# A change to a kernel

A Trainium2 kernel in raw Bass. Each change is traced through the code before it is run; then its result is given, and at the end why.

## The inputs

From the reference program:

~~~python
D_MODEL = 1024
BATCH = 1
SEQ = 256
DEPTH = 1
DEC_BATCH = 1
DEC_SEQ = 1024
PAST_LEN = 128
N_META = 16
RWKV_HEADS = 8
RWKV_HEAD_DIM = 64
RWKV_WIDTH = RWKV_HEADS * RWKV_HEAD_DIM
DIFF_HEADS = 4
DIFF_QK_DIM = 64
DIFF_V_DIM = 2 * DIFF_QK_DIM
DIFF_WIDTH = DIFF_HEADS * DIFF_V_DIM
MIX_WIDTH = RWKV_WIDTH + DIFF_WIDTH
DIFF_QK_WIDTH = DIFF_HEADS * 2 * DIFF_QK_DIM
IN_WIDTH = 3 * RWKV_WIDTH + 2 * DIFF_QK_WIDTH + DIFF_WIDTH
DECAY_LORA = 64
AAA_LORA = 64
GATE_LORA = 160
CONV_WIDTH = 3
ROPE_THETA = 500000.0
ROPE_DIMS = DIFF_QK_DIM // 4
D_FF = -(-8 * D_MODEL // (3 * 256)) * 256
Q_BLOCK = 128
NORM_EPS = 1e-6
GN_EPS = 64e-5
DECAY_SCALE = math.exp(-0.5)
kernel_name = "hymba_rwkv7_diffattn_encoder"
~~~

The reference program's inputs, by name, type and shape:

~~~text
x_prompt: float32 [1, 256, 1024]
x_sample: float32 [1, 1024, 1024]
meta_tokens: float32 [16, 1024]
ln1_g: float32 [1, 1024]
w_in: float32 [1, 1024, 3072]
conv_rkv: float32 [1, 3, 1536]
mix_w: float32 [1, 2, 1024]
mix_a: float32 [1, 2, 1024]
mix_g: float32 [1, 1024]
decay_w0: float32 [1, 2, 512]
decay_w1: float32 [1, 2, 1024, 64]
decay_w2: float32 [1, 2, 64, 512]
aaa_a0: float32 [1, 2, 512]
aaa_a1: float32 [1, 2, 1024, 64]
aaa_a2: float32 [1, 2, 64, 512]
gate_g1: float32 [1, 1024, 160]
gate_g2: float32 [1, 160, 512]
k_k: float32 [1, 512]
k_a: float32 [1, 512]
r_k: float32 [1, 8, 64]
lnx_g: float32 [1, 512]
lnx_b: float32 [1, 512]
q_norm_g: float32 [1, 64]
k_norm_g: float32 [1, 64]
diff_lambdas: float32 [1, 4, 64]
subln_g: float32 [1, 128]
w_out: float32 [1, 1024, 1024]
ln2_g: float32 [1, 1024]
w_gate: float32 [1, 1024, 2816]
w_up: float32 [1, 1024, 2816]
w_down: float32 [1, 2816, 1024]
~~~

## The kernel

This version passes the check below. Parts that the changes do not touch are left out, as marked.

~~~python
import math
from contextlib import ExitStack
import numpy as np
import concourse.bass as bass
from concourse import mybir
from concourse.alu_op_type import AluOpType as ALU
F32 = mybir.dt.float32
F32R = mybir.dt.float32r
ACT = mybir.ActivationFunctionType
AX_X = mybir.AxisListType.X
ds = bass.ds
P = 128
D = 1024
META = 16
LEN_A, LEN_B = META + 256, META + 1024
TOK = LEN_A + LEN_B
KT = D // P
# ... lines 18 to 22 left out
CH = 64
CH_A, CH_B = -(-LEN_A // CH), -(-LEN_B // CH)
CHUNKS = CH_A + CH_B
PAD_B = CH_A * CH
PTOK = CHUNKS * CH
TT = -(-TOK // P)
RW = 512
FT = RW // P
HEADS = 4
# ... lines 32 to 37 left out
BLK = 32
GS = 4
NG = -(-CHUNKS // GS)
UNITS = GS * 2 * FT
EACH = 2 * FT
# ... lines 43 to 47 left out
VRUNS = [(0, 2, P), (2, 3, LEN_A % P), (3, 11, P), (11, 12, LEN_B % P)]
PCOLS = {}
_at = 0
# ... lines 51 to 56 left out
def shape_constants():
# ... lines 58 to 74 left out
        before = s[:, None] < t[None, :] if d == 0 else s[:, None] > t[None, :]
# ... lines 76 to 80 left out
    swap = np.zeros((P, P), np.float32)
# ... lines 82 to 89 left out
    cos, sin = np.ones((P, TOK), np.float32), np.zeros((P, TOK), np.float32)
# ... lines 91 to 102 left out
SCOLS, _at = {}, 0
for _name, _a in SMALL.items():
    SCOLS[_name] = (_at, _a.shape[1])
    _at += _a.shape[1]
NSMALL = _at
SMALL_ARRAY = np.concatenate(list(SMALL.values()), axis=1)
SCRATCH_KIND = "Internal"
PRIMED = 2
AHEAD_M = 2
class Ctx(ExitStack):
    def __init__(self, nc, stage):
        super().__init__()
        self.nc, self.stage, self.sems = nc, stage, []
    def sb(self, name, shape, dtype=F32):
# ... lines 117 to 122 stand in the diff
    def lend(self, sems):
        self.sems = [own for own in self.sems if all(own is not sem for sem in sems)]
        return sems
    def reset(self):
        self.nc.clear_and_free_semaphores(self.sems)
        self.nc.all_engine_barrier()
        self.sems = []
    def prime(self, eng, done=()):
        done = dict(done)
        for i, sem in enumerate(self.sems):
            eng.sem_inc(sem, PRIMED + done.get(i, 0))
    def place(self, sem):
        return [i for i, own in enumerate(self.sems) if own is sem][0]
class Chain:
    def __init__(self, eng, sem, base=0):
        self.eng, self.sem, self.base, self.n = eng, sem, base, 0
    def __call__(self, ins):
        self.n += 1
        ins.then_inc(self.sem, 1)
        self.eng.wait_ge(self.sem, PRIMED + self.base + self.n)
# ... lines 143 to 148 left out
        last = nc.tensor.matmul(out[:, w * head.shape[1]:(w + 1) * head.shape[1]], squares[:, w * P:(w + 1) * P], head,
                                start=True, stop=True)
    return last
def spread(nc, out, values, ident, tokens):
    for w in range(-(-tokens // P)):
        tn = min(P, tokens - w * P)
        last = nc.tensor.matmul(out[:, w * P:w * P + tn], values[:, w * P:(w + 1) * P], ident[:, 0:tn],
                                start=True, stop=True)
# ... lines 157 to 164 left out
def norm_project(nc, g):
# ... lines 166 to 168 left out
    with Ctx(nc, "pj") as c:
        packed = [c.sb(f"packed{s}", (P, KT, P)) for s in range(2)]
        w = [[c.sb(f"w{s}{part}", (P, KT, P), F32R) for part in ("high", "rest")] for s in range(2)]
        raw = [c.sb(f"raw{s}", (P, TOK)) for s in range(2)]
        mixed = [c.sb(f"mixed{s}", (P, TOK)) for s in range(2)]
        own = g.early[:, 0:4 * D].rearrange("p (s d) -> p s d", d=D)
        ident = g.ident
        ss, mean, rms, rstd = (c.sb(n, (P, TT)) for n in ("ss", "mean", "rms", "rstd"))
# ... lines 177 to 186 left out
        scaled, turned, taken, high, rest = (c.sem(n) for n in ("scaled", "turned", "taken", "high", "rest"))
        looped = list(c.sems)
# ... lines 189 to 198 left out
        with nc.Block() as block:
            @block.sync
            def _(sp):
                def load_x(t):
                    if t >= len(places):
                        sp.wait_ge(turned, PRIMED + 2 * (t - len(places) + LENT + 1))
# ... lines 205 to 218 left out
                sp.dma_start(ident[:, :], g.small_of("ident")).then_inc(ident_in, 16)
# ... lines 220 to 237 left out
            def _(pe):
                def turn(t):
                    pe.wait_ge(scaled, PRIMED + t + 1)
                    for b in range(2):
                        if t:
                            pe.wait_ge(taken, PRIMED + 2 * t + b - 1)
                        for k in range(KT // 2):
                            at = (b * KT // 2 + k) * P
# ... lines 246 to 278 left out
            def _(act):
# ... lines 280 to 282 left out
                def root(t):
                    act.wait_ge(averaged, PRIMED + t + 1)
                    nc.scalar.activation(rms[:, t:t + 1], mean[:, t:t + 1], ACT.Sqrt).then_inc(rooted, 1)
# ... lines 286 to 288 left out
                def high_part(t):
                    act.wait_ge(taken, PRIMED + 2 * t + 2)
                    at = slice(t * P, (t + 1) * P)
# ... lines 292 to 322 left out
            def _(dve):
# ... lines 324 to 334 left out
                def remainder(t):
                    dve.wait_ge(high, PRIMED + t + 1)
                    at = slice(t * P, (t + 1) * P)
# ... lines 338 to 380 left out
def lora_in(nc, g):
    SLOTS = 12
# ... lines 383 to 386 left out
    with Ctx(nc, "lo") as c:
# ... lines 388 to 398 left out
        loaded, factors, edges, summed = c.sem("loaded"), c.sem("factors"), c.sem("edges"), c.sem("summed")
# ... lines 400 to 406 left out
        with nc.Block() as block:
# ... lines 408 to 440 left out
            def _(dve):
# ... lines 442 to 445 left out
                nc.vector.tensor_copy(near[:, :, LEN_A - 1:LEN_A + 1], x[:, :, LEN_A - 2:LEN_A + 2:3]).then_inc(edges, 1)
                nc.vector.tensor_copy(near[:, :, 0:TOK:TOK - 1], x[:, :, 1:TOK - 1:TOK - 3]).then_inc(edges, 1)
                dve.wait_ge(factors, 2)
                dve.wait_ge(edges, 2)
                for j, (turn, k, name, d) in enumerate(ITEMS):
# ... lines 451 to 456 left out
                    at = mixed[j % SLOTS][:, :]
# ... lines 458 to 467 left out
            def _(pe):
# ... lines 469 to 506 left out
                pe.wait_ge(loaded, 16)
# ... lines 508 to 515 left out
            def _(act):
# ... lines 517 to 525 left out
                def keep(turn, parts, kept=copied):
# ... lines 527 to 534 left out
                    last.then_inc(kept, 1)
# ... lines 536 to 550 left out
                    weigh(j)
                keep(1, both(0, acc))
# ... lines 553 to 558 stand in the diff
        r, k, v = [g.r_first, c.sb("r1", (P, PTOK))], [g.k_first, c.sb("k1", (P, PTOK))], slots("v")
        w2 = [g.w2_first, c.sb("w21", (P, 2, P))]
        heads, head_sum, ident, first, keep = g.heads, g.head_sum, g.ident, g.first_sb, g.keep_sb
# ... lines 562 to 566 left out
        tot = c.sb("tot", (P, 2, CHUNKS))
        st = c.sb("st", (P, 2, 2 * TT))
        sx = [c.sb(f"sx{d}", (P, CHUNKS, 4, CH)) for d in range(2)]
        psa, psb, psq = c.ps("psa", (P, 3 * 512)), c.ps("psb", (P, 3 * 512)), c.ps("psq")
        zeroed, fixed = c.sem("zeroed"), c.sem("fixed")
        kr_in, v_in = ([c.sem(f"{n}{s}") for s in range(2)] for n in ("kr_in", "v_in"))
        squared, sums, floored, rooted, inverted, rows, spreads, normed = (
            c.sem(n) for n in ("squared", "sums", "floored", "rooted", "inverted", "rows", "spreads", "normed"))
        w_prod, a_prod, sig_w, sig_a, affine = (c.sem(n) for n in ("w_prod", "a_prod", "sig_w", "sig_a", "affine"))
        scanned, mirrored, sums_read, exped, ready = (c.sem(n) for n in ("scanned", "mirrored", "sums_read", "exped", "ready"))
        kd_ready, av_ready, kd_added, kd_summed, bonus_prod, bonus = (
# ... lines 578 to 583 stand in the diff
        KR, V = 80, 32
        PARTS = (slice(0, CHUNKS // 2), slice(CHUNKS // 2, CHUNKS))
        def kr_loaded(eng, f):
            if f:
                eng.wait_ge(kr_in[f % 2], KR * ((f + 1) // 2))
        c.callback(c.reset)
        with nc.Block() as block:
            @block.sync
            def _(sp):
                def load_kr(f):
# ... lines 594 to 597 left out
                    for n, t in ((1, k), (0, r)):
                        for a, ln, p in SEQS:
                            row = (n * FT + f) * P
                            sp.dma_start(t[s][:, p:p + ln], g.proj[row:row + P, a:a + ln]).then_inc(kr_in[s], 16)
                def load_v(f):
                    s = f % 2
                    for a, ln, p in SEQS:
                        row = (2 * FT + f) * P
                        sp.dma_start(v[s][:, p:p + ln], g.proj[row:row + P, a:a + ln]).then_inc(v_in[s], 16)
                def store_bonus(f):
                    sp.wait_ge(bonus, f + 1)
                    sp.dma_start(g.bonus[f * P:(f + 1) * P, :], bon[:, :]).then_inc(bonus_stored, 16)
                sp.wait_ge(zeroed, 5)
# ... lines 611 to 616 stand in the diff
                        if f + 1 < FT:
                            load_v(f + 1)
                    for d in both:
                        if (f, d) != (FT - 1, 1):
                            sp.wait_ge(ready, 2 * f + d + 1)
                            sp.dma_start(g.sx[d, f], sx[d][:, :, :, :].rearrange("p c x t -> p (c x t)")).then_inc(sx_stored[d], 16)
# ... lines 623 to 625 left out
                for i, chunks in enumerate(PARTS):
                    sp.wait_ge(ready, 2 * FT + i)
# ... lines 628 to 633 stand in the diff
                nc.gpsimd.memset(chunked(ex[0])[:, :, 0:1], 1.0).then_inc(zeroed, 1)
                for t in (k[1], r[1], *v):
# ... lines 636 to 641 stand in the diff
                    for lo in range(0, PTOK, 512):
                        hi = min(lo + 512, PTOK)
                        last = nc.tensor.matmul(ps[:, lo:hi], lhsT, rhs[:, lo:hi], start=True, stop=True)
                    last.then_inc(sem, 1)
                def for_w(f, d):
# ... lines 647 to 649 left out
                    elif f >= 2:
# ... lines 651 to 663 left out
                def spread_norms(f):
# ... lines 665 to 668 left out
                    spread(nc, psa, q, ident, PTOK).then_inc(spreads, 1)
# ... lines 670 to 693 left out
            def _(act):
# ... lines 695 to 699 left out
                def root(f):
                    act.wait_ge(floored, f + 1)
                    nc.scalar.activation(st[:, 0, :], st[:, 0, :], ACT.Sqrt).then_inc(rooted, 1)
                def to_rows(f):
                    act.wait_ge(inverted, f + 1)
                    nc.scalar.copy(q[:, :].rearrange("p (a b) -> p a b", b=HD), by_rows(st[:, 1, :], 2)).then_inc(rows, 1)
# ... lines 706 to 770 left out
            def _(dve):
# ... lines 772 to 800 left out
                def last_operands(f):
                    tt(g.etot[:, 1, f, :], tot[:, 1, :], keep[:, 1, :], ALU.mult)
                    dve.wait_ge(av_ready, 2 * f + 2)
                    for chunks in PARTS:
                        o = lambda x: sx[1][:, chunks, SLOT[1][x], :]
                        of = lambda t: chunked(t)[:, chunks, :]
# ... lines 807 to 862 left out
HALVES = (slice(0, CH), slice(CH, P))
QUADS = tuple(slice(BLK * q, BLK * (q + 1)) for q in range(P // BLK))
QTOK = TOK // len(QUADS)
# ... lines 866 to 870 left out
def substitute(nc, pool, at, inv, tmp, chain):
    PAIR = 2
# ... lines 873 to 877 left out
    for lo in range(0, NG, PAIR):
        grp = slice(lo, lo + PAIR)
        for j in range(BLK - 1):
            rows, cols = BLK - 1 - j, j + 1
            shape = [P, PAIR, rows, cols]
# ... lines 883 to 887 left out
def chunks_and_mix(nc, g):
    LAST, FIRSTS = CHUNKS - 1, CHUNKS // 2
    TILES, PAIRS = FIRSTS, EACH // 2
# ... lines 891 to 902 left out
    with Ctx(nc, "ch") as c:
        masks, same, decay, ident = g.masks, g.same, g.decay, g.turner
# ... lines 905 to 909 left out
        kept = c.sb("kept", (P, EACH, CH))
# ... lines 911 to 914 left out
        two = lambda name: [c.sem(f"{name}{d}") for d in range(2)]
        zeroed = c.sem("zeroed")
        ops_in = [[[c.sem(f"ops_in{d}{x}{s}") for s in range(3)] for x in range(2)] for d in range(2)]
        v_in = [[c.sem(f"v_in{d}{s}") for s in range(3)] for d in range(2)]
# ... lines 919 to 931 left out
        scaled, turned, gated_y, done = c.sem("scaled"), c.sem("turned"), c.sem("gated_y"), c.sem("done")
# ... lines 933 to 939 left out
        CHAN, TOKS = HALVES, HALVES[::-1]
# ... lines 941 to 948 left out
        with nc.Block() as block:
# ... lines 950 to 959 left out
                def load_v(d, n):
                    if n >= 3:
                        sp.wait_ge(s_done[d], n - 2)
                    at = chunk_at(d, n) * FT * CH
                    sp.dma_start(vs[n % 3][TOKS[d], d, :, :].rearrange("p (x f) t -> p x (f t)", x=2),
                                 g.vt_dram[:, at:at + FT * CH].rearrange("(x t) w -> t x w", x=2)).then_inc(v_in[d][n % 3], 16)
# ... lines 966 to 1113 left out
            def _(pool):
# ... lines 1115 to 1157 left out
                for m in range(LATE):
                    pool.wait_ge(gated_y, m + 1)
                    pool.wait_ge(shifted, gates_of(m))
                    for x in range(2):
                        at = TILES - 1 - m + x * (2 * m + 1)
# ... lines 1163 to 1165 left out
            def _(act):
                copy = nc.scalar.copy
# ... lines 1168 to 1211 left out
                def root(b):
                    lo, hi = BATCHES[b]
                    act.wait_ge(floored, b + 1)
                    nc.scalar.activation(st[:, 1, lo:hi, :], st[:, 0, lo:hi, :], ACT.Sqrt).then_inc(rooted, 1)
# ... lines 1216 to 1233 left out
            def _(dve):
# ... lines 1235 to 1253 left out
                def add_y(d, n):
                    dve.wait_ge(s_done[d], n + 1)
                    dve.wait_ge(bst_copied[d], n + 1)
                    if n < FIRSTS:
                        if n >= 2:
                            dve.wait_ge(y_moved[d][n % 2], 16 * (n // 2))
                        to = y_row[n % 2][TOKS[d], :, :]
                    else:
                        to = g.y_last[TOKS[d], n - FIRSTS, :, :]
                    tt(flat(to), to_state[d][TOKS[d], :], flat(bst[d][n % 2][TOKS[d], :, :]), ALU.add).then_inc(y_added[d], 1)
# ... lines 1264 to 1298 left out
                def shift(i):
                    k, lo, hi = GATES[i]
                    dve.wait_ge(gates, i + 1)
                    at = g.bon[:, k, lo:hi]
                    nc.vector.scalar_tensor_tensor(out=at, in0=at, scalar=par("lnx_b", k), in1=gate[i % 4][:, 0:hi - lo],
                                                   op0=ALU.add, op1=ALU.mult).then_inc(shifted, 1)
                def with_gate(m):
                    dve.wait_ge(turned, m + 1)
# ... lines 1307 to 1335 left out
                for m in range(LATE, TILES):
                    dve.wait_ge(gated_y, m + 1)
                    at = two_chunks(m)
                    tt(z[:, :, at, :], z[:, :, at, :], bonus[:, :, at, :], ALU.add).then_inc(done_late, 1)
# ... lines 1340 to 1358 stand in the diff
        room = g.vt[:, :, :, :].rearrange("p h w t -> p (h w t)")
        WIDTH = 2 * FT * 2 * CH
        ab = [[room[:, (2 * s + d) * WIDTH:(2 * s + d + 1) * WIDTH].rearrange("p (n f x t) -> p n f x t", n=2, f=FT, t=CH)
               for d in range(2)] for s in range(SLOTS)]
        psn, banks = c.ps("psn", (P, 3 * 512)), c.ps("banks", (P, BANKS * 512))
# ... lines 1364 to 1371 stand in the diff
            [c.sem(f"{n}{s}") for s in range(2)] for n in ("loaded", "swp_in", "v_in", "below_stored", "v_stored"))
# ... lines 1373 to 1384 stand in the diff
            def _(sp):
                def load_raw(t):
                    if t >= 2:
                        sp.wait_ge(cosed, t - 1)
                        sp.wait_ge(squared, t - 1)
                    row = (3 * FT + t) * P
                    sp.dma_start(raw[t % 2][:, :], g.proj[row:row + P, :]).then_inc(loaded[t % 2], 16)
                def load_swapped(t):
# ... lines 1393 to 1395 left out
                    for lo in (0, HD):
                        for to, of in ((lo, lo + 8), (lo + 8, lo)):
                            sp.dma_start(swp[t % 2][to:to + 8, :], g.proj[row + of:row + of + 8, :]).then_inc(swp_in[t % 2], 16)
                def load_ab(m):
                    if m >= SLOTS:
                        sp.wait_ge(products, 2 * (m - SLOTS) + 2)
                    for n in (2 * m, 2 * m + 1):
                        for d in range(2):
                            lo = (chunk_at(d, n) * 4 + AB_AT) * CH
# ... lines 1405 to 1412 stand in the diff
                def store_below(grp):
                    sp.wait_ge(kept, last_of(grp))
                    for q in (1, 3):
                        sp.dma_start(g.below[q // 2, :, grp], below[grp % 2][QUADS[q], :, :].rearrange("p a b -> p (a b)")
                                     ).then_inc(below_stored[grp % 2], 16)
                def load_heads(h):
                    row = (5 * FT + h) * P
                    sp.dma_start(head_rows[h][:, 0:TOK], g.proj[row:row + P, :]).then_inc(heads_in[h], 16)
                def store_v(r):
                    sp.wait_ge(v_copied, r + 1)
# ... lines 1423 to 1438 stand in the diff
                m = SLOTS
                for t in range(TILES):
                    if t + 2 < TILES:
                        load_raw(t + 2)
                        load_swapped(t + 2)
                    while m < PAIRS_N and 2 * (m - SLOTS) + 2 <= 3 * t + 2:
                        load_ab(m)
                        m += 1
# ... lines 1447 to 1456 stand in the diff
                        sp.wait_ge(squared, t + 1)
                        load_heads(2 * i)
                        sp.wait_ge(sums, t + 1)
# ... lines 1460 to 1468 stand in the diff
                                  for sem in sems]
            @block.gpsimd
            def _(pool):
# ... lines 1472 to 1480 stand in the diff
                    pe.wait_ge(squared, t + 1)
                    if t:
                        pe.wait_ge(meaned, t)
                    for q, quad in enumerate(QUADS):
                        last = nc.tensor.matmul(psq[quad, 0:QTOK], mean[:, :], sq[t % 2][:, q * QTOK:(q + 1) * QTOK], start=True, stop=True)
# ... lines 1486 to 1491 stand in the diff
                        q = lo // QTOK
                        last = nc.tensor.matmul(psn[:, lo:hi], heads[:, q * P:(q + 1) * P], rows[t % 2][:, lo - q * QTOK:hi - q * QTOK],
                                                start=True, stop=True)
                    last.then_inc(spreads, 1)
                def part(n):
                    m, x = n // 2, n % 2
                    pe.wait_ge(ab_in[m % SLOTS], 64 * (m // SLOTS + 1))
                    if n >= BANKS:
                        pe.wait_ge(kept, n - BANKS + 1)
                    bank = banks[:, n % BANKS * 512:(n % BANKS + 1) * 512]
                    for u in range(2 * FT):
                        for d in range(2):
                            left, right = (ab[m % SLOTS][d][HALVES[x], u // FT, u % FT, i, :] for i in range(2))
                            last = nc.tensor.matmul(bank[HALVES[d], u * CH:(u + 1) * CH], left, right, start=True, stop=True)
# ... lines 1506 to 1519 stand in the diff
                        at, f = q // FT * CH, q % FT
# ... lines 1521 to 1529 stand in the diff
                    part(3 * t + 1)
                    sum_up(t + 1)
# ... lines 1532 to 1549 stand in the diff
                def root(t):
                    act.wait_ge(inverted, t + 1)
                    if t >= 2:
                        act.wait_ge(spreads, t - 1)
                    nc.scalar.activation(rows[t % 2][:, :], st[t % 2][:, :], ACT.Sqrt).then_inc(rooted, 1)
                def keep(n):
                    grp = n // GS
                    act.wait_ge(products, n + 1)
                    if n % GS == 0 and grp >= 2:
                        act.wait_ge(turned, grp - 1)
                        act.wait_ge(below_stored[grp % 2], 32 * (grp // 2))
                    got = banks[:, n % BANKS * 512:(n % BANKS + 1) * 512].rearrange("p (u t) -> p u t", t=CH)
                    to = slice(n % GS * 2 * FT, (n % GS + 1) * 2 * FT)
                    for q, quad in enumerate(QUADS):
                        lo = q % 2 * BLK
                        nc.scalar.copy(diag[grp % 2][quad, to, :], got[quad, :, lo:lo + BLK])
                    for q in (1, 3):
                        last = nc.scalar.copy(below[grp % 2][QUADS[q], to, :], got[QUADS[q], :, 0:BLK])
                    last.then_inc(kept, 1)
                def keep_v(r):
                    lo, hi, _at, _n = RANGES[r]
                    act.wait_ge(v_turned, r + 1)
                    if r >= 2:
                        act.wait_ge(v_stored[r % 2], 16 * (r // 2))
# ... lines 1574 to 1581 stand in the diff
                    if t + 2 < TILES:
                        square(t + 2)
# ... lines 1584 to 1591 stand in the diff
                    dve.wait_ge(sums, t + 1)
                    if t >= 2:
                        dve.wait_ge(rooted, t - 1)
                    nc.vector.tensor_scalar(st[t % 2][:, :], psq[:, 0:QTOK], 1e-6, None, ALU.add).then_inc(meaned, 1)
                    dve.wait_ge(meaned, t + 1)
                    nc.vector.reciprocal(st[t % 2][:, :], st[t % 2][:, :]).then_inc(inverted, 1)
                def with_sin(t):
                    dve.wait_ge(swp_in[t % 2], 64 * (t // 2 + 1))
# ... lines 1600 to 1606 stand in the diff
                    dve.wait_ge(cosed, t + 1)
                    nc.vector.tensor_tensor(rot[t % 2][:, :], nrm[:, :], rot[t % 2][:, :], ALU.add).then_inc(added, 1)
                def scaled(t):
                    dve.wait_ge(added, t + 1)
                    dve.wait_ge(spreads, t + 1)
                    out, scale = (g.qr[:, t, :], HD ** -0.5) if t < HEADS else (g.kr[:, t - HEADS, :], 1.0)
                    nc.vector.scalar_tensor_tensor(out=out, in0=rot[t % 2][:, :], scalar=scale, in1=psn[:, 0:TOK],
                                                   op0=ALU.mult, op1=ALU.mult).then_inc(roped, 1)
# ... lines 1615 to 1630 stand in the diff
                for t in range(TILES):
                    scaled(t)
                    if t + 1 < TILES:
                        with_sin(t + 1)
                        inverse(t + 1)
# ... lines 1636 to 1643 stand in the diff
    for a, ln, _p in SEQS:
        pieces = -(-ln // P)
# ... lines 1646 to 1649 left out
    units = [(h,) + u for h in range(HEADS) for u in units]
    ALL = len(units)
    with Ctx(nc, "at") as c:
        ident = c.sb("ident", (P, P))
        pr = [[c.sb(f"pr{s}{x}", (P, LEN_B)) for x in range(2)] for s in range(2)]
        amT = [c.sb(f"amT{s}", (P, 9, P)) for s in range(2)]
        st = [c.sb(f"st{s}", (P, 2, 4)) for s in range(2)]
        lam = c.sb("lam", (P, 4 * HD))
        lams = c.sb("lams", (P, 4))
        solve_tmp = c.sb("solve_tmp", (P, 2, BLK * BLK // 4))
        inverses = c.sb("inverses", (P, NG, BLK, BLK))
        solve_chain, solved = c.sem("solve_chain"), c.sem("solved")
        pS = [c.ps(f"pS{x}", (P, 3 * 512)) for x in range(2)]
        pT, pO = c.ps("pT"), c.ps("pO")
        ident_in, lam_in, chain, lamb = c.sem("ident_in"), c.sem("lam_in"), c.sem("chain"), c.sem("lamb")
        two = lambda name: [c.sem(f"{name}0"), c.sem(f"{name}1")]
        scores, maxed, exped = two("scores"), two("maxed"), two("exped")
        diffed, outs, ocopied = c.sem("diffed"), c.sem("outs"), c.sem("ocopied")
        turned, act_copied, tail_copied = c.sem("turned"), c.sem("act_copied"), c.sem("tail_copied")
        tiles_of = [[range(0, 4), range(4, 7), range(7, 9)] if u[3] == LEN_B else [range(0, 3)] for u in units]
# ... lines 1670 to 1676 left out
        def copied(eng, k, b):
            if b == 0:
                eng.wait_ge(act_copied, PRIMED + act0[k] + 1)
            else:
                eng.wait_ge(tail_copied, PRIMED + dve0[k] + AFTER[b])
# ... lines 1682 to 1694 left out
        with nc.Block() as block:
            @block.sync
            def _(sp):
                c.prime(sp)
                sp.dma_start(ident[:, :], g.small_of("ident")).then_inc(ident_in, 16)
                sp.dma_start(lam[:, :], g.lambdas.partition_broadcast(P)).then_inc(lam_in, 16)
                sp.wait_ge(solved, PRIMED + 1)
                sp.dma_start(g.inverses, inverses[:, :, :, :].rearrange("p a i j -> p (a i j)")).then_inc(solved, 16)
# ... lines 1703 to 1709 left out
            def _(pe):
# ... lines 1711 to 1722 left out
                def turn(k, b):
# ... lines 1724 to 1731 left out
                    last.then_inc(turned, 1)
# ... lines 1733 to 1757 left out
            def _(act):
# ... lines 1759 to 1763 left out
                def turn_copy(k, b):
                    act.wait_ge(turned, PRIMED + bat0[k] + b + 1)
                    if b == 0:
                        act.wait_ge(outs, PRIMED + k - 1)
                    copy_batch(nc.scalar.copy, k, b).then_inc(act_copied, 1)
# ... lines 1769 to 1826 left out
def attention_out_and_solve_out(nc, g):
    NU = OUT_TILES
    with Ctx(nc, "as") as c:
# ... lines 1830 to 1836 left out
        ident, sg = c.sb("ident", (P, P)), c.sb("sg", (P, 1))
# ... lines 1838 to 1846 left out
        squared, summed, floored, inverted, rooted, scaled, turned, kept = (
# ... lines 1848 to 1853 left out
        with nc.Block() as block:
# ... lines 1855 to 1924 left out
            def _(pe):
# ... lines 1926 to 1937 left out
                def second(grp):
# ... lines 1939 to 1942 left out
                    for u in range(len(steps_of(grp)) * 2 * FT):
                        for d in range(2):
                            q = QUADS[2 * d]
                            one, two = by_row[q, grp, u, :], half[grp % 2][q, u, :]
# ... lines 1947 to 1971 left out
                def root():
                    act.wait_ge(inverted, 1)
                    nc.scalar.activation(st[:, 2, :, :], st[:, 1, :, :], ACT.Sqrt).then_inc(rooted, 1)
# ... lines 1975 to 2008 left out
def out_project(nc, g):
    with Ctx(nc, "op") as c:
        w_high, w_low = (c.sb(n, (P, KT, D), F32R) for n in ("w_high", "w_low"))
        m_high, m_low = ([c.sb(f"{n}{s}", (P, KT, P), F32R) for s in range(2)] for n in ("m_high", "m_low"))
        ident = c.sb("ident", (P, P))
# ... lines 2014 to 2024 left out
        CW = HALF // 2
# ... lines 2026 to 2042 left out
        loaded = [c.sem(f"loaded{s}") for s in range(2)]
        products = [c.sem(f"products{s}") for s in range(2)]
        added, squared, rooted, scaled = c.sem("added"), c.sem("squared"), c.sem("rooted"), c.sem("scaled")
        chain = [c.sem(f"chain{s}") for s in range(2)]
        turned, taken = c.sem("turned"), c.sem("taken")
# ... lines 2048 to 2051 left out
        with nc.Block() as block:
# ... lines 2053 to 2234 left out
            def _(dve):
# ... lines 2236 to 2296 left out
                def hidden(m):
                    rest_up(m + 1, 0)
                    dve.wait_ge(f_silued, PRIMED + m + 1)
                    for n in range(2):
                        dve.wait_ge(f_upped, PRIMED + 2 * m + n + 1)
                        at = cut(g.ff_gate, n * CW, CW)
                        done = nc.vector.tensor_tensor(at, f_up_ps[m][:, n, 0:CW], at, ALU.mult)
# ... lines 2304 to 2314 left out
def ffn(nc, g):
    CW = HALF // 2
# ... lines 2317 to 2319 left out
    with Ctx(nc, "ff") as c:
        hh, hl = (c.sb(n, (P, FFT, HALF), F32R) for n in ("hh", "hl"))
        raw = [cut(g.ff_raw, s * D, D) for s in range(2)]
# ... lines 2323 to 2330 left out
        loaded, cut_high, cut_low, used = (by_slot(n) for n in ("loaded", "cut_high", "cut_low", "used"))
# ... lines 2332 to 2334 left out
        rows = [c.sem(f"rows{t}") for t in range(SPLIT)]
# ... lines 2336 to 2342 left out
        with nc.Block() as block:
            @block.sync
            def _(sp):
                ahead = [(loaded[y], 16 * AHEAD_M + 16) for y in range(2)] + [(sem[y], AHEAD_M + 1) for sem in (cut_high, cut_low) for y in range(2)]
# ... lines 2347 to 2489 left out
            def _(dve):
# ... lines 2491 to 2494 left out
                def tile(half, m, s):
                    rest(0, turn_of(half, m) + 1)
                    dve.wait_ge(silued, PRIMED + half * FFT + m + 1)
                    for n in range(2):
                        dve.wait_ge(upped, PRIMED + 2 * (half * FFT + m) + n + 1)
                        done = nc.vector.tensor_tensor(gate[:, n * CW:(n + 1) * CW], up_ps[s][n][:, 0:CW],
# ... lines 2501 to 2535 left out
class Tensors:
# ... lines 2537 to 2550 left out
        self.cos = dram["cos"]
        self.sin = dram["sin"]
        self.first = dram["first"]
        self.keep = dram["keep"]
    def small_of(self, name):
        lo, wd = SCOLS[name]
        return self.small[:, lo:lo + wd]
def encoder(nc, g):
    scratch = lambda name, shape: nc.dram_tensor(f"dram_{name}", list(shape), F32, kind=SCRATCH_KIND).ap()
    g.proj = scratch("proj", (3072, TOK))
# ... lines 2561 to 2564 left out
    g.inverses = scratch("inverses", (P, NG * BLK * BLK))
# ... lines 2566 to 2569 left out
    with Ctx(nc, "all") as whole:
        g.par_sb = whole.sb("par", (P, NPAR))
        with Ctx(nc, "mixer") as mixer:
            g.etot = mixer.sb("etot", (P, 2, FT, CHUNKS))
            with Ctx(nc, "lora") as lora:
                g.hid = lora.sb("hid", (P, 2, PTOK))
                g.early = lora.sb("early", (P, 3 * PTOK + 4 * P + 2 + 2 * CHUNKS))
# ... lines 2577 to 2579 left out
                g.heads, g.ident, g.head_sum = small[:, 2 * P:3 * P], small[:, 3 * P:4 * P], small[:, 4 * P:4 * P + 2]
                g.keep_sb = small[:, 4 * P + 2:].rearrange("p (d c) -> p d c", d=2)
                with Ctx(nc, "n") as norm:
                    g.nT = norm.sb("nT", (P, KT, TT * P))
                    with Ctx(nc, "parts") as parts:
# ... lines 2585 to 2590 stand in the diff
                room = g.y_first[:, :, :, :].rearrange("p m e t -> p (m e t)")
                g.rot_room = [room[:, n * TOK:(n + 1) * TOK] for n in range(2)]
                g.o_rows = room[:, 0:HEADS * OUT_TILES * P].rearrange("p (h u t) -> p h u t", h=HEADS, t=P)
                with Ctx(nc, "solve") as solve:
                    g.at = solve.sb("at", (P, NG, BLK, BLK))
                    with Ctx(nc, "heads") as kept:
# ... lines 2597 to 2602 stand in the diff
                    g.y_square = rows.sb("y_square", (P, CHUNKS // 2, EACH))
                    g.est = rows.sb("est", (P, NG, UNITS, CH))
                    g.masks, g.same = rows.sb("masks", (P, 4 * CH)), rows.sb("same", (P, CH))
                    g.decay, g.turner = rows.sb("decay", (P, EACH, CHUNKS)), rows.sb("turner", (P, P))
# ... lines 2607 to 2610 left out
                    g.w2 = room[:, after + 2 * PTOK:after + 2 * PTOK + 2 * RW].rearrange("p (h t) -> p h t", t=RW)
# ... lines 2612 to 2627 left out
    rows = [column(a["ln1_g"][0]), column(a["ln2_g"][0])]
# ... lines 2629 to 2666 left out
~~~

## The check

Each version is built for the chip and then run in the instruction-level simulator with its race detector on. The run must end, and the outputs must be finite and agree with the reference within bounds. A version can fail by a data race, a semaphore race, a deadlock, NaN or inf, wrong values, a read of memory that it has not written, or a refusal by the build. The simulator fills memory that was never written with NaN and refuses most reads of bytes that still belong to an earlier tile.

## Change 1, to the kernel above

~~~diff
--- before.py
+++ after.py
@@ -117,6 +117,8 @@
         return self.enter_context(self.nc.sbuf_tensor(f"{self.stage}_{name}", list(shape), dtype))
     def ps(self, name, shape=(P, 512)):
         return self.enter_context(self.nc.psum_tensor(f"{self.stage}_{name}", list(shape), F32))
+    def far(self, name, shape):
+        return self.enter_context(self.nc.sbuf_tensor(f"{self.stage}_{name}", list(shape), F32, side="right"))
     def sem(self, name):
         self.sems.append(self.nc.alloc_semaphore(name=f"{self.stage}_{name}"))
         return self.sems[-1]
@@ -553,6 +555,7 @@
                 for j in range(ENDS[1] + SLOTS, ENDS[2]):
                     weigh(j)
                 keep(2, both(1, acc2)[0:1])
+RANGES = ((0, CH_A, 0, LEN_A), (17, CHUNKS, LEN_A + 12 * CH, LEN_B - 12 * CH), (CH_A, 11, LEN_A, 6 * CH), (11, 17, LEN_A + 6 * CH, 6 * CH))
 def prep(nc, g):
     with Ctx(nc, "pr") as c:
         slots = lambda name: [c.sb(f"{name}{s}", (P, PTOK)) for s in range(2)]
@@ -578,6 +581,7 @@
             c.sem(n) for n in ("kd_ready", "av_ready", "kd_added", "kd_summed", "bonus_prod", "bonus"))
         sx_stored = [c.sem(f"sx_stored{d}") for d in range(2)]
         bonus_stored, a_made = c.sem("bonus_stored"), c.sem("a_made")
+        ahead_in, v_zeroed = c.sem("ahead_in"), c.sem("v_zeroed")
         par = lambda name, off: cut(g.par_sb, PCOLS[name] + off, 1)
         chunked = lambda t: t[:, :].rearrange("p (c t) -> p c t", t=CH)
         both = (0, 1)
@@ -611,6 +615,13 @@
                 load_kr(1)
                 load_v(0)
                 load_v(1)
+                for to, of in ((g.raw_first, g.proj[3 * FT * P:(3 * FT + 1) * P, :]), (g.cos_sb, g.cos), (g.sin_sb, g.sin),
+                               *((t, g.small_of(name)) for name, t in g.ahead_small.items())):
+                    sp.dma_start(to[:, :], of).then_inc(ahead_in, 16)
+                for rows_at in range(2):
+                    _lo, _hi, at, n = RANGES[rows_at]
+                    sp.dma_start(g.v_rows[rows_at][:, :, 0:n], g.proj[2 * RW:3 * RW, at:at + n].rearrange("(f p) t -> p f t", p=P)
+                                 ).then_inc(ahead_in, 16)
                 for f in range(FT):
                     if f >= 1:
                         store_bonus(f - 1)
@@ -628,6 +639,8 @@
                     sp.dma_start(g.sx[1, FT - 1, :, 4 * CH * chunks.start:4 * CH * chunks.stop],
                                  sx[1][:, chunks, :, :].rearrange("p c x t -> p (c x t)")).then_inc(sx_stored[1], 16)
                 g.sx_stored, g.bonus_stored = c.lend(sx_stored), c.lend([bonus_stored])[0]
+                g.ahead_in, g.v_zeroed = c.lend([ahead_in, v_zeroed])
+                g.ahead_loads = 16 * (3 + len(g.ahead_small) + 2)
                 g.sx_stores, g.bonus_stores = (16 * FT, 16 * (FT + len(PARTS) - 1)), 16 * FT
             @block.gpsimd
             def _(pool):
@@ -636,6 +649,9 @@
                     for a, ln, p in SEQS:
                         last = nc.gpsimd.memset(t[:, p + ln:PAD_B if p == 0 else PTOK], 0.0)
                     last.then_inc(zeroed, 1)
+                for rows_at in range(2):
+                    lo, hi, _at, n = RANGES[rows_at]
+                    nc.gpsimd.memset(g.v_rows[rows_at][:, :, n:(hi - lo) * CH], 0.0).then_inc(v_zeroed, 1)
             @block.tensor
             def _(pe):
                 def product(ps, lhsT, rhs, sem):
@@ -1340,19 +1356,17 @@
 def solve_and_attention_in(nc, g):
     TILES, BANKS, SLOTS = 2 * HEADS, 3, 3
     PAIRS_N = CHUNKS // 2
-    RANGES = ((0, CH_A, 0, LEN_A), (17, CHUNKS, LEN_A + 12 * CH, LEN_B - 12 * CH), (CH_A, 11, LEN_A, 6 * CH), (11, 17, LEN_A + 6 * CH, 6 * CH))
     with Ctx(nc, "sa") as c:
         two = lambda name, n=TOK: [c.sb(f"{name}{s}", (P, n)) for s in range(2)]
-        raw, sq0 = two("raw"), c.sb("sq0", (P, TOK))
-        mean, heads = c.sb("mean", (P, BLK)), c.sb("heads", (P, len(QUADS) * P))
-        swap, ident, centre = c.sb("swap", (P, P)), c.sb("ident", (P, P)), c.sb("centre", (P, CH))
+        raw, sq0 = [g.raw_first, c.sb("raw1", (P, TOK))], c.sb("sq0", (P, TOK))
+        heads = c.sb("heads", (P, len(QUADS) * P))
+        mean, ident, swap, centre = (g.ahead_small[n] for n in ("quarter_mean", "ident", "swap", "centre"))
         swapped = c.sb("swapped", (P, 2))
         st = [c.sb(f"st{s}", (P, QTOK)) for s in range(2)]
+        rows = [c.sb(f"rows{s}", (P, QTOK)) for s in range(2)]
+        vt = [c.sb(f"vt{s}", (P, 6 * FT, CH)) for s in range(2)]
         swp, nrm, rot = two("swp"), c.sb("nrm", (P, TOK)), g.rot_room
-        rows = [c.sb(f"rows{s}", (P, QTOK)) for s in range(2)]
-        cos, sin = c.sb("cos", (P, TOK)), c.sb("sin", (P, TOK))
-        v = [c.sb(f"v{s}", (P, FT, 6 * CH)) for s in range(2)]
-        vt = [c.sb(f"vt{s}", (P, 6 * FT, CH)) for s in range(2)]
+        cos, sin, v = g.cos_sb, g.sin_sb, g.v_rows
         sq = [sq0, c.sb("sq1", (P, TOK))]
         diag = [c.sb(f"diag{s}", (P, UNITS, BLK)) for s in range(2)]
         below = [c.sb(f"below{s}", (P, UNITS, BLK)) for s in range(2)]
@@ -1364,8 +1378,8 @@
         psq, psg = c.ps("psq"), c.ps("psg")
         squared, sums, meaned, rooted, inverted, spreads, roped = (
             c.sem(n) for n in ("squared", "sums", "meaned", "rooted", "inverted", "spreads", "roped"))
-        small_in, wide_in, blanked, swap_made, swap_kept = (
-            c.sem(n) for n in ("small_in", "wide_in", "blanked", "swap_made", "swap_kept"))
+        small_in, blanked, swap_made, swap_kept = (
+            c.sem(n) for n in ("small_in", "blanked", "swap_made", "swap_kept"))
         sined, cosed, added = (c.sem(n) for n in ("sined", "cosed", "added"))
         heads_turned, heads_copied, v_turned, v_copied = (c.sem(n) for n in ("heads_turned", "heads_copied", "v_turned", "v_copied"))
         loaded, swp_in, v_in, below_stored, v_stored = (
@@ -1373,12 +1387,20 @@
         ab_in = [c.sem(f"ab_in{s}") for s in range(SLOTS)]
         heads_in = [c.sem(f"heads_in{h}") for h in range(HEADS)]
         head_rows = (raw[0], sq[0], raw[1], sq[1])
-        v_zeroed, products, kept, turned = (c.sem(n) for n in ("v_zeroed", "products", "kept", "turned"))
+        products, kept, turned = (c.sem(n) for n in ("products", "kept", "turned"))
+        heads_by_act = c.sem("heads_by_act")
         last_of = lambda grp: min((grp + 1) * GS, CHUNKS)
         turned_in = lambda t: [grp for grp in range(NG) if 3 * t - 2 < last_of(grp) - 1 <= 3 * t + 1]
         gamma = lambda t: cut(g.par_sb, PCOLS[("q_norm_g", "k_norm_g")[t // HEADS]], 1)
-        c.sems += [*g.sx_stored, g.bonus_stored]
+        c.sems += [*g.sx_stored, g.bonus_stored, g.ahead_in, g.v_zeroed]
         sx_done = lambda eng: [eng.wait_ge(g.sx_stored[d], g.sx_stores[d]) for d in range(2)]
+        DVE_HEADS, ACT_HEADS = (0, 1, 3), (2,)
+        head_bank = lambda h: banks if h in ACT_HEADS else psn
+        def keep_heads(copy, eng, h):
+            eng.wait_ge(heads_turned, h + 1)
+            for w0, w1, n in VRUNS:
+                last = copy(g.vt[0:n, h, w0:w1, :].rearrange("p w t -> p (w t)"), head_bank(h)[0:n, w0 * P:w1 * P])
+            return last
         c.callback(c.reset)
         with nc.Block() as block:
             @block.sync
@@ -1405,8 +1427,7 @@
                             sp.dma_start(ab[m % SLOTS][d][:, n % 2, :, :, :].rearrange("p f x t -> p f (x t)"),
                                          g.sx[d, :, :, lo:lo + 2 * CH].rearrange("f p x -> p f x")).then_inc(ab_in[m % SLOTS], 16)
                 def load_v(r):
-                    if r >= 2:
-                        sp.wait_ge(v_turned, r - 1)
+                    sp.wait_ge(v_turned, r - 1)
                     _lo, _hi, at, n = RANGES[r]
                     sp.dma_start(v[r % 2][:, :, 0:n], g.proj[2 * RW:3 * RW, at:at + n].rearrange("(f p) t -> p f t", p=P)
                                  ).then_inc(v_in[r % 2], 16)
@@ -1423,16 +1444,12 @@
                     lo, hi, _at, _n = RANGES[r]
                     sp.dma_start(g.vt_dram[:, lo * FT * CH:hi * FT * CH], vt[r % 2][:, 0:(hi - lo) * FT, :].rearrange("p a b -> p (a b)")
                                  ).then_inc(v_stored[r % 2], 16)
-                load_raw(0)
-                for t, name in ((mean, "quarter_mean"), (heads, "quarter_heads"), (ident, "ident"), (swap, "swap"), (centre, "centre")):
-                    sp.dma_start(t[:, :], g.small_of(name)).then_inc(small_in, 16)
+                sp.dma_start(heads[:, :], g.small_of("quarter_heads")).then_inc(small_in, 16)
                 load_raw(1)
                 sx_done(sp)
                 load_ab(0)
                 sp.wait_ge(blanked, 2)
                 load_swapped(0)
-                sp.dma_start(sin[:, :], g.sin).then_inc(wide_in, 16)
-                sp.dma_start(cos[:, :], g.cos).then_inc(wide_in, 16)
                 load_ab(1)
                 load_swapped(1)
                 load_ab(2)
@@ -1447,10 +1464,9 @@
                     if t:
                         for grp in turned_in(t - 1):
                             store_below(grp)
-                    if t == 1:
-                        sp.wait_ge(v_zeroed, 2)
-                        load_v(0)
-                        load_v(1)
+                    if t < 2:
+                        load_v(t + 2)
+                        store_v(t)
                     if t >= TILES - 2:
                         i = t - (TILES - 2)
                         sp.wait_ge(cosed, t + 1)
@@ -1460,9 +1476,6 @@
                         load_heads(2 * i + 1)
                 for grp in turned_in(TILES - 1):
                     store_below(grp)
-                for r in (2, 3):
-                    load_v(r)
-                    store_v(r - 2)
                 store_v(2)
                 store_v(3)
                 g.solve_stored = [(sem, n) for sems, n in ((c.lend(below_stored), 32 * (NG // 2)), (c.lend(v_stored), 16 * (len(RANGES) // 2)))
@@ -1472,9 +1485,6 @@
                 sx_done(pool)
                 for s in range(2):
                     nc.gpsimd.memset(swp[s][:, :], 0.0).then_inc(blanked, 1)
-                for r in range(2):
-                    lo, hi, _at, n = RANGES[r]
-                    nc.gpsimd.memset(v[r][:, :, n:(hi - lo) * CH], 0.0).then_inc(v_zeroed, 1)
             @block.tensor
             def _(pe):
                 def sum_up(t):
@@ -1486,6 +1496,8 @@
                     last.then_inc(sums, 1)
                 def spread_roots(t):
                     pe.wait_ge(rooted, t + 1)
+                    if t == 0:
+                        pe.wait_ge(small_in, 16)
                     if t:
                         pe.wait_ge(roped, t)
                     for lo, hi in zip(BANK_CUTS, BANK_CUTS[1:]):
@@ -1506,14 +1518,17 @@
                     last.then_inc(products, 1)
                 def turn_heads(h):
                     pe.wait_ge(heads_in[h], 16)
-                    if h:
-                        pe.wait_ge(heads_copied, h)
+                    if h in ACT_HEADS:
+                        pe.wait_ge(v_copied, len(RANGES))
+                    elif h:
+                        pe.wait_ge(heads_copied, DVE_HEADS.index(h))
                     for w, (t0, tn) in enumerate(VTILES):
-                        last = nc.tensor.transpose(psn[0:tn, w * P:(w + 1) * P], head_rows[h][:, t0:t0 + tn], ident[:, :])
+                        last = nc.tensor.transpose(head_bank(h)[0:tn, w * P:(w + 1) * P], head_rows[h][:, t0:t0 + tn], ident[:, :])
                     last.then_inc(heads_turned, 1)
                 def turn_v(r):
                     lo, hi, _at, _n = RANGES[r]
-                    pe.wait_ge(v_in[r % 2], 16 * (r // 2 + 1))
+                    if r >= 2:
+                        pe.wait_ge(v_in[r % 2], 16)
                     if r:
                         pe.wait_ge(v_copied, r)
                     for q in range((hi - lo) * FT):
@@ -1521,9 +1536,13 @@
                         for h in HALVES:
                             last = nc.tensor.matmul(banks[h, q * CH:(q + 1) * CH], v[r % 2][h, f, at:at + CH], centre[h, :], start=True, stop=True)
                     last.then_inc(v_turned, 1)
-                pe.wait_ge(small_in, 80)
+                pe.wait_ge(g.ahead_in, g.ahead_loads)
                 nc.tensor.matmul(psg[:, 0:2], swap[:, :], cut(g.par_sb, PCOLS["q_norm_g"], 2), start=True, stop=True).then_inc(swap_made, 1)
+                pe.wait_ge(g.v_zeroed, 2)
+                turn_v(0)
                 sum_up(0)
+                turn_v(1)
+                pe.wait_ge(v_copied, 2)
                 part(0)
                 for t in range(TILES - 1):
                     spread_roots(t)
@@ -1532,18 +1551,20 @@
                     part(3 * t + 2)
                     part(3 * t + 3)
                 spread_roots(TILES - 1)
-                pe.wait_ge(v_zeroed, 2)
                 pe.wait_ge(kept, CHUNKS)
-                turn_v(0)
+                turn_v(2)
                 pe.wait_ge(roped, TILES)
                 turn_heads(0)
-                for j in range(1, HEADS):
-                    turn_v(j)
-                    turn_heads(j)
+                turn_v(3)
+                for h in range(1, HEADS):
+                    turn_heads(h)
             @block.scalar
             def _(act):
                 def square(t):
-                    act.wait_ge(loaded[t % 2], 16 * (t // 2 + 1))
+                    if t:
+                        act.wait_ge(loaded[t % 2], 16 * ((t + 1) // 2))
+                    else:
+                        act.wait_ge(g.ahead_in, g.ahead_loads)
                     if t >= 2:
                         act.wait_ge(sums, t - 1)
                     nc.scalar.activation(sq[t % 2][:, 0:TOK], raw[t % 2][:, :], ACT.Square).then_inc(squared, 1)
@@ -1574,8 +1595,11 @@
                     n = (hi - lo) * FT
                     nc.scalar.copy(vt[r % 2][:, 0:n, :].rearrange("p a b -> p (a b)"), banks[:, 0:n * CH]).then_inc(v_copied, 1)
                 square(0)
+                act.wait_ge(g.sx_stored[0], g.sx_stores[0])
+                keep_v(0)
+                keep_v(1)
+                root(0)
                 square(1)
-                root(0)
                 keep(0)
                 for t in range(TILES - 1):
                     keep(3 * t + 1)
@@ -1584,8 +1608,10 @@
                     root(t + 1)
                     keep(3 * t + 2)
                     keep(3 * t + 3)
-                for r in range(len(RANGES)):
+                for r in (2, 3):
                     keep_v(r)
+                for h in ACT_HEADS:
+                    keep_heads(nc.scalar.copy, act, h).then_inc(heads_by_act, 1)
             @block.vector
             def _(dve):
                 def inverse(t):
@@ -1600,7 +1626,8 @@
                     nc.vector.scalar_tensor_tensor(out=rot[t % 2][:, :], in0=swp[t % 2][:, :], scalar=cut(swapped, t // HEADS, 1),
                                                    in1=sin[:, :], op0=ALU.mult, op1=ALU.mult).then_inc(sined, 1)
                 def with_cos(t):
-                    dve.wait_ge(loaded[t % 2], 16 * (t // 2 + 1))
+                    if t:
+                        dve.wait_ge(loaded[t % 2], 16 * ((t + 1) // 2))
                     nc.vector.scalar_tensor_tensor(out=nrm[:, :], in0=raw[t % 2][:, :], scalar=gamma(t),
                                                    in1=cos[:, :], op0=ALU.mult, op1=ALU.mult).then_inc(cosed, 1)
                     dve.wait_ge(sined, t + 1)
@@ -1615,16 +1642,11 @@
                 def turn_diag(grp):
                     dve.wait_ge(kept, last_of(grp))
                     nc.vector.transpose(g.at[:, grp, :, :], diag[grp % 2][:, :, :].rearrange("p u c -> p c u")).then_inc(turned, 1)
-                def keep_heads(h):
-                    dve.wait_ge(heads_turned, h + 1)
-                    for w0, w1, n in VRUNS:
-                        last = nc.vector.tensor_copy(g.vt[0:n, h, w0:w1, :].rearrange("p w t -> p (w t)"), psn[0:n, w0 * P:w1 * P])
-                    last.then_inc(heads_copied, 1)
                 dve.wait_ge(swap_made, 1)
                 nc.vector.tensor_copy(swapped[:, :], psg[:, 0:2]).then_inc(swap_kept, 1)
                 dve.wait_ge(swap_kept, 1)
                 inverse(0)
-                dve.wait_ge(wide_in, 32)
+                dve.wait_ge(g.ahead_in, g.ahead_loads)
                 with_sin(0)
                 with_cos(0)
                 dve.wait_ge(g.bonus_stored, g.bonus_stores)
@@ -1636,8 +1658,8 @@
                         with_cos(t + 1)
                     for grp in turned_in(t):
                         turn_diag(grp)
-                for h in range(HEADS):
-                    keep_heads(h)
+                for h in DVE_HEADS:
+                    keep_heads(nc.vector.tensor_copy, dve, h).then_inc(heads_copied, 1)
 def attention(nc, g):
     units = []
     v0 = 0
@@ -2585,6 +2607,10 @@
                         g.nh, g.nl = (parts.sb(n, (P, KT, TT * P), F32R) for n in ("nh", "nl"))
                         norm_project(nc, g)
                     lora_in(nc, g)
+                ahead = Ctx(nc, "ahead")
+                g.raw_first, g.cos_sb, g.sin_sb = (ahead.far(n, (P, TOK)) for n in ("raw", "cos", "sin"))
+                g.v_rows = [ahead.far(f"v{s}", (P, FT, 6 * CH)) for s in range(2)]
+                g.ahead_small = {n: ahead.far(n, (P, SCOLS[n][1])) for n in ("quarter_mean", "ident", "swap", "centre")}
                 prep(nc, g)
             with Ctx(nc, "first") as first:
                 g.y_first, g.z0 = first.sb("y_first", (P, CHUNKS // 2, EACH, CH)), first.sb("z0", (P, HEADS, OUT_TILES))
@@ -2597,6 +2623,7 @@
                         g.qr, g.kr = kept.sb("qr", (P, HEADS, TOK)), kept.sb("kr", (P, HEADS, TOK))
                         g.vt = kept.sb("vt", (P, HEADS, len(VTILES), P))
                         solve_and_attention_in(nc, g)
+                        ahead.close()
                         attention(nc, g)
                 with Ctx(nc, "rows") as rows:
                     g.y_last = rows.sb("y_last", (P, CHUNKS // 2, EACH, CH))
~~~

### Trace

1. The hunks, in order.
   - `Ctx.far` allocates SBUF with `side="right"`.
   - `RANGES` moves to module level.
   - `prep` gains `ahead_in` and `v_zeroed`, nine loads on sync and two gpsimd memsets, and lends both semaphores.
   - `solve_and_attention_in` takes raw[0], cos, sin, v and four small constants from `g`. It moves `rows` and `vt` ahead of `swp`, and drops `wide_in` and its own `v_zeroed`.
   - `store_v`, `turn_v` and `keep_v` for ranges 0 and 1 move to the front. `turn_heads(2)` goes to `banks` and is copied by Scalar.
   - The waits on `loaded[0]` shift by one load. `encoder` opens `ahead` before `prep` and closes it before `attention`.

2. Constants: TOK = 1312, CHUNKS = 22, PTOK = 1408, TILES = 8, QTOK = 328, UNITS = 32, NG = 6. The ranges hold 5, 5, 6 and 6 chunks, with n = 272, 272, 384 and 384.

3. Count of `ahead_in`: three wide loads, four small and two for v make nine, or 144. `16 * (3 + len(g.ahead_small) + 2)` is also 144. PE, Scalar's `square(0)` and Vector all wait for the full total, so no partial count is used. `v_zeroed` receives 2 and PE waits for 2. Both are lent before `prep` resets, and `c.sems +=` puts them in the later reset. The counts agree.

4. Who writes v before `turn_v(0)`? The DMA fills 0:272 and the memset fills 272:320, where (5-0)*64 = 320. `turn_v(0)` reads five blocks of 64, ending at 320. Range 1 is the same. Range 2 loads all 384 columns after `sp.wait_ge(v_turned, 1)`. Every byte read has a writer.

5. Loads of raw: raw[0] for t = 0 no longer increments `loaded[0]`. Tile 2 waits 16*(3//2) = 16, tile 1 waits 16, tile 3 waits 32 and tile 6 waits 48. Slot 0 receives tiles 2, 4 and 6, and slot 1 receives 1, 3, 5 and 7. The counts match. `load_raw(2)` waits for `cosed` 1 and `squared` 1 before overwriting raw[0].

6. Can the early turn collide in `banks`? `turn_v(0)` writes 20*64 = 1280 columns, which is three banks. Scalar copies on `v_turned` 1, `turn_v(1)` waits for `v_copied` 1, and `pe.wait_ge(v_copied, 2)` precedes `part(0)`. Later parts follow on PE. `turn_v(2)` follows `kept` 22, and `turn_v(3)` waits for `v_copied` 3. That closes the bank conflict.

7. Is there a cycle at the start? Scalar runs `square(0)`, the sx wait, then `keep_v(0)` and `keep_v(1)`. PE runs `turn_v(0)`, `sum_up(0)` and `turn_v(1)`, the last needing only `keep_v(0)`. `root(0)` needs Vector's `inverse(0)`, which needs `sums` 1, already issued. Sync at t = 0 waits for `v_turned` 1 and `v_copied` 1, and neither depends on a later load. `keep_v(2)` needs `v_stored[0]` 16 from `store_v(0)` at t = 0. No cycle.

8. Heads: `heads_turned` rises 1, 2, 3, 4. Vector takes 1, 2 and 4, and Scalar takes 3. `turn_heads(1)` waits for `heads_copied` 1 and `turn_heads(3)` for 2, so psn is free each time. `turn_heads(2)` waits for `v_copied` 4 before writing `banks`. The copies into `g.vt`, which holds the ab slots, follow all matmuls through `kept` 22. Scalar and Vector may both read PSUM at once, but `banks` and `psn` are separate allocations of whole banks. These orders hold.

9. Space: the far tiles take 3*5248 + 2*6144 + 4*352 = 29440 bytes per partition. In the solving stage that replaces the same amount of local tiles. In `prep` it is added, and several tiles of `prep` are on left-out lines, so that total cannot be formed.

10. The old owners at the new addresses: `vt` and `rows` are first written after `act.wait_ge(g.sx_stored[0], ...)`. Whether `bon` or sx[1] lies below them depends on left-out allocations, so this stays undecided.

11. The next owners matter too, because `v_stored` is lent, so its last stores may outlive the reset. Offsets from the base under `kept`, before the change: raw 10496, sq0 to 15744, mean and heads to 17920, swap, ident and centre to 19200, swapped and st to 21832, swp to 32328, nrm to 37576, rows to 40200, cos and sin to 50696, v to 62984, vt 62984 to 75272. `below` was higher still.

12. After the change: raw1 to 5248, sq0 to 10496, heads to 12544, swapped and st to 15176, rows to 17800, vt[0] to 23944, vt[1] to 30088, swp to 40584, nrm to 45832, sq1 to 51080, diag to 59272, below to 67464. Small padding would not alter the picture.

13. `attention` starts from the same base: ident 512, pr 4*4160 to 17152, amT 2*4608 to 26368, st to 26432, lam to 27456, lams, solve_tmp to about 29520, inverses 24576 to about 54096. Formerly all of it ended below vt. Now `lam` lies inside vt[1], and amT, solve_tmp and inverses also overlap vt.

14. Is the read of vt[1] finished before `lam` is written? `store_v(3)` reads all 6144 bytes of vt[1] and raises `v_stored[1]` to 32. The only other wait on that semaphore in the solving stage is `keep_v(3)`, for 16, which covers `store_v(1)`. The total of 32 goes into `g.solve_stored` and the semaphore escapes the reset. The reset's engine barrier does not wait for a DMA of sync. In `attention`, sync executes `c.prime(sp)`, loads ident, then `sp.dma_start(lam[:, :], ...)`, with no wait between.

15. Does one queue order them? The Trainium skill's page on DMA says nothing orders DMAs across the sixteen engines, and that only the full completion count is an ordering. Both DMAs issue from sync, but no printed wait takes `v_stored[1]` to 32 before the write. Lines 1682 to 1694 could hold one; lending the semaphores past the reset would then gain little.

16. `below` ends the new layout above 54096, so its late stores stay clear. The exposed read is that of vt alone.

17. Forecast: the handshakes within the solving stage close. The weak place is the moved `vt`, whose last unwaited store is overlapped by `lam` (and by solve_tmp and inverses) in the following stage. The likeliest first failure is a data race there. What remains uncertain is a wait on left-out lines, and the unformed space total of `prep`.

Verdict before the run: it fails with a data race (chance of passing: 42 in 100).

### Result

The version failed with a data race.

~~~text
RaceCondition: Single-core race (core 0)
WRITE(at_inverses) without proper synchronization with prior op READ(sa_vt1) that updates sa_v_stored1 to 32, but this WRITE only waited on sa_v_stored1 >= 16 since its last clear or decrement (20 increments before that are not counted). The prior op is SDMA packets on HWDGE queue of SP (qSPDynamicHW) engines 0,1,2,3,4,5,6,7,8,9,10,11,12,13,14,15 (#225 on engine 0).
Prior Instruction I-2336 :  SP DMACopy wait:S[sa_v_copied]>=4 out=[dt.float32@dram_vt_set+2816:[[5632, 128], [1, 1536]]] in=[dt.float32@sa_vt1_set:[[1536, 128], [1, 1536]]] queue=qSPDynamicHW mode=Copy oob_is_err=True cce_op=AluOpType.bypass single_packet=False ant_dge_precooked=True  update:S[sa_v_stored1]+=16
Current Instruction I-3526 :  PL Memset wait:S[at_solve_chain]>=2 out=[dt.float32@at_inverses_set:[[6144, 128], [1, 6144]]] mode=Const constant=0  update:S[at_solve_chain]++1
~~~

## Trying a fix

Step 14 found it: `store_v(3)` reads `sa_vt1` and takes `v_stored[1]` to 32, while in the solving stage only `keep_v(3)` waits, for 16. Pool's memset of `at_inverses` is the write that steps 13 and 17 also named. A repair must wait for the full totals before `attention`.

~~~diff
--- before.py
+++ after.py
@@ -1481,4 +1481,6 @@
                 g.solve_stored = [(sem, n) for sems, n in ((c.lend(below_stored), 32 * (NG // 2)), (c.lend(v_stored), 16 * (len(RANGES) // 2)))
                                   for sem in sems]
+                for sem, n in g.solve_stored:
+                    sp.wait_ge(sem, n)
             @block.gpsimd
             def _(pool):
~~~

Sync now reaches the barrier of the reset only after `v_stored` is 32 and `below_stored` 96 in both slots, so `lam` and `inverses` follow the reads. The `below` wait covers later owners of its lowered addresses. Two stores per `vt` slot and six per `below` slot supply these totals, all issued before the waits, and no space is added. The remaining risk is a second conflict in a later stage, on left-out lines. Chance of passing: 85 in 100.

The patched version passed the check.

The pass confirms that waiting for the full totals ends the reported race. It was not run on a chip. The patch cures the fault but adds more order than needed: the last `vt` stores no longer overlap `attention`, and the `below` wait was not tested alone. That wait guesses at owners on left-out lines; step 16 clears `below` in `attention`. "A repair must wait" is too strong, since separate addresses would also serve.

## Why change 1 failed

A DMA of sync still reading a tile has to be known complete, as by a wait for its full completion count, before an engine such as Pool writes another tile on those bytes; a barrier of the engines does not supply that. Before the change placement was the protection: `vt` began at 62984, above every printed tile of `attention`, while now, by the unpadded offsets of steps 12 and 13, the last 568 bytes of `vt[1]` coincide with the first of `inverses`.

A chip would be exposed too (not run): by the Trainium skill's DMA page only the full completion count shows that the data has landed, so the store could send zeros to `g.vt_dram`.

The trace in hindsight. The forecast of the trace was right. Steps 11 to 14 decided it and hold. Step 15 went too far in taking the full completion count as the only ordering: within one ring, that is one queue of one DMA engine, a later packet's write comes after an earlier packet's read. The load of `lam` and the store of `vt[1]` share the queue of sync, so their packets are ordered wherever they also share a DMA engine, while Pool's memset has no such order. Steps 14 and 17 put `lam` in front, which does lie inside `vt[1]` (26432 to 27456), but the race was reported on `inverses`, listed beside it; no run shows whether the `lam` pair would also be reported. Step 15's doubt about waits on left-out lines is settled for the memset. Steps 9 and 10 rested on left-out allocations of `prep`; the failing build reached simulation and the patched version passed with the same tiles, which settles both the space and the old owners for this check.

To carry over. When a change removes or reorders tiles in a stage whose last DMA stores are waited for only in a later stage, recompute the byte offsets of the stored tiles and compare them with every tile written before that wait; the old order may have been the only protection.
